# A change to a kernel

A Trainium2 kernel in Tile. Each change is traced through the code before it is run; then its result is given, and at the end why.

## The inputs

From the reference program:

~~~python
D_MODEL = 1024
BATCH = 1
SEQ = 512
DEPTH = 1
DN_HEADS = 8
DN_HEAD_DIM = 128
DN_DIM = DN_HEADS * DN_HEAD_DIM
DN_CHUNK = 64
CONV_WIDTH = 4
SGU_GROUPS = 8
SGU_GROUP_DIM = 128
SGU_DIM = SGU_GROUPS * SGU_GROUP_DIM
SGU_CHUNK = 128
N_GROUPS = 4
EXPERTS_PER_GROUP = 4
N_EXPERTS = N_GROUPS * EXPERTS_PER_GROUP
TOP_K_IN_GROUP = 2
EXPERT_FF = 256
DEEPNORM_ALPHA = (2.0 * DEPTH) ** 0.25
DEEPNORM_BETA = (8.0 * DEPTH) ** -0.25
LN_EPS = 1e-5
NORM_EPS = 1e-6
PROJ_SIZES = (3 * DN_DIM, DN_DIM, DN_HEADS, DN_HEADS, 2 * SGU_DIM, D_MODEL, D_MODEL)
PROJ_DIM = sum(PROJ_SIZES)
kernel_name = "hybrid_deltanet_sgu_hmoe_deepnorm"
_drawn_inputs = setup_inputs
def setup_inputs(seed: int = 0) -> dict:
    key = jax.random.key(seed)
    ks = jax.random.split(key, 24)
    f32 = jnp.float32
    nrm = lambda k, shape, scale: jax.random.normal(k, shape, f32) * scale
    dt = jnp.exp(jax.random.uniform(ks[4], (DEPTH, DN_HEADS), f32,
                                    minval=float(np.log(1e-3)), maxval=float(np.log(1e-1))))
    return {
        "x": nrm(ks[0], (BATCH, SEQ, D_MODEL), 1.0),
        "w_in": nrm(ks[1], (DEPTH, D_MODEL, PROJ_DIM), D_MODEL ** -0.5),
        "conv_w": nrm(ks[2], (DEPTH, CONV_WIDTH, 3 * DN_DIM), CONV_WIDTH ** -0.5),
        "a_log": jnp.log(jax.random.uniform(ks[3], (DEPTH, DN_HEADS), f32, minval=1.0, maxval=16.0)),
        "dt_bias": dt + jnp.log(-jnp.expm1(-dt)),
        "dn_norm_g": 1.0 + nrm(ks[5], (DEPTH, DN_HEAD_DIM), 0.1),
        "w_dn_out": nrm(ks[6], (DEPTH, DN_DIM, D_MODEL), DN_DIM ** -0.5),
        "sgu_ln_g": 1.0 + nrm(ks[7], (DEPTH, SGU_DIM), 0.1),
        "sgu_ln_b": nrm(ks[8], (DEPTH, SGU_DIM), 0.02),
        "spatial_w": nrm(ks[9], (DEPTH, SGU_GROUPS, SGU_CHUNK, SGU_CHUNK), 0.05),
        "spatial_b": 1.0 + nrm(ks[10], (DEPTH, SGU_GROUPS, SGU_CHUNK), 0.1),
        "w_sgu_out": nrm(ks[11], (DEPTH, SGU_DIM, D_MODEL), SGU_DIM ** -0.5),
        "w_out": nrm(ks[12], (DEPTH, D_MODEL, D_MODEL), D_MODEL ** -0.5 * DEEPNORM_BETA),
        "ln1_g": 1.0 + nrm(ks[13], (DEPTH, D_MODEL), 0.1),
        "ln1_b": nrm(ks[14], (DEPTH, D_MODEL), 0.02),
        "router_group_w": nrm(ks[15], (DEPTH, D_MODEL, N_GROUPS), D_MODEL ** -0.5),
        "router_group_b": nrm(ks[16], (DEPTH, N_GROUPS), 0.01),
        "router_expert_w": nrm(ks[17], (DEPTH, D_MODEL, N_EXPERTS), D_MODEL ** -0.5),
        "router_expert_b": nrm(ks[18], (DEPTH, N_EXPERTS), 0.01),
        "expert_w_gate": nrm(ks[19], (DEPTH, N_EXPERTS, D_MODEL, EXPERT_FF), D_MODEL ** -0.5),
        "expert_w_up": nrm(ks[20], (DEPTH, N_EXPERTS, D_MODEL, EXPERT_FF), D_MODEL ** -0.5),
        "expert_w_down": nrm(ks[21], (DEPTH, N_EXPERTS, EXPERT_FF, D_MODEL), EXPERT_FF ** -0.5 * DEEPNORM_BETA),
        "ln2_g": 1.0 + nrm(ks[22], (DEPTH, D_MODEL), 0.1),
        "ln2_b": nrm(ks[23], (DEPTH, D_MODEL), 0.02),
    }
def setup_inputs(seed=0):
    import zlib
    import numpy as np
    out = dict(_drawn_inputs(seed))
    spreads = {}
    factors = {'dn_norm_g': 2.798,
     'sgu_ln_g': 5.025,
     'sgu_ln_b': 45.889,
     'spatial_b': 2.847,
     'router_group_b': 26.886,
     'router_expert_b': 29.559,
     'ln2_b': 2.925}
    for name, (base, spread) in spreads.items():
        noise = np.random.default_rng([zlib.crc32(name.encode()), seed]).standard_normal(out[name].shape)
        drawn = base * np.exp(spread * noise) if base else spread * noise
        out[name] = __import__('jax').numpy.asarray(drawn.astype(out[name].dtype))
    for name, factor in factors.items():
        out[name] = (out[name] * factor).astype(out[name].dtype)
    return out
~~~

## The kernel

This version passes the check below. Parts that the changes do not touch are left out, as marked.

~~~python
import math
from contextlib import ExitStack
import numpy as np
import concourse.bass as bass
import concourse.tile as tile
from concourse import mybir
from concourse._compat import with_exitstack
F32 = mybir.dt.float32
F32R = mybir.dt.float32r
F16 = mybir.dt.float16
BF16 = mybir.dt.bfloat16
I32 = mybir.dt.int32
# ... lines 13 to 15 left out
D = 1024
S = 512
NT = 4
H = 8
KT = 8
NE = 16
FF = 256
ALPHA = 2.0 ** 0.25
LN_EPS = 1e-5
NORM_EPS = 1e-6
NEG = -1e30
CAP = 128
NBLK = S // CAP
COLS = {"q": 0, "k": 1024, "v": 2048, "z": 3072, "ab": 4096, "u": 4112, "vs": 5136, "gdn": 6160, "gsgu": 7184}
@with_exitstack
def body(ctx: ExitStack, tc: tile.TileContext, P: dict, out, dbg=None):
    nc = tc.nc
    dbg = dbg or {}
    V, A, G, T, SP = nc.vector, nc.scalar, nc.gpsimd, nc.tensor, nc.sync
    psA = ctx.enter_context(tc.tile_pool(name="psA", bufs=4, space=bass.MemoryType.PSUM))
    psB = ctx.enter_context(tc.tile_pool(name="psB", bufs=4, space=bass.MemoryType.PSUM))
    dram = ctx.enter_context(tc.tile_pool(name="dram", bufs=1, space=bass.MemoryType.DRAM))
# ... lines 38 to 40 left out
    first = nc.sbuf_base
# ... lines 42 to 52 left out
    def reg(kb, *shape, dt=F32):
        n = int(np.prod(shape))
        o = int(round(kb * 256))
        assert o + n <= n_all, (kb, shape)
        return shaped(place(o, n, dt), shape)
# ... lines 58 to 62 left out
    def pa():
        t = psA.tile([128, 512], F32, name="pa")
        return t
    def pb():
        t = psB.tile([128, 512], F32, name="pb")
        return t
    def v3(ap, b=128):
        return ap.rearrange("p (a b) -> p a b", b=b)
# ... lines 71 to 77 left out
    def cst(*shape, dt=F32, parts=128):
        ap, coff[0] = carve(coff[0], shape, dt, parts)
        return ap
    def temps(kb, limit_kb):
        o = [int(kb * 256)]
        def get(*shape, dt=F32, parts=128):
            ap, o[0] = carve(o[0], shape, dt, parts)
            assert o[0] <= limit_kb * 256, (kb, o)
            return ap
        return get
    et = temps(168, 184)
    jp = et(128, dt=I32)
    G.iota(jp, pattern=[[1, 128]], base=0, channel_multiplier=-1)
    ident = cst(128)
    V.tensor_scalar(ident, jp, 0.0, None, op0=ALU.is_equal)
    def bcast(src_ap, n):
        return bass.AP(tensor=src_ap.tensor, offset=src_ap.offset, ap=[[0, 128], [1, n]])
    def brow(al, src_ap, n):
        t = al(n)
        SP.dma_start(t, bcast(src_ap, n))
        return t
    XR = reg(104, NT, D)
    XHI = regr(0, KT, S)
    XLO = regr(16, KT, S)
    x_in = P["x"][0].rearrange("(i p) d -> p i d", p=128)
    for hh in range(2):
        for i in range(NT):
            SP.dma_start(XR[:, i, hh * 512:hh * 512 + 512], x_in[:, i, hh * 512:hh * 512 + 512])
    w_in = P["w_in"][0]
    K = tc.keep_in_program_order
# ... lines 108 to 110 left out
    def split(raw, lo, hi, eng=V, pin=lambda ins: ins):
        pin(A.activation(hi, raw, AF.Copy))
        pin(eng.tensor_tensor(lo, raw, f_(hi), ALU.subtract))
    def wfetch(src):
        i = wcnt[0]
        wcnt[0] += 1
        raw, lo = both(WRAW[i % 3], KT, 256)
        SP.dma_start(raw, src.rearrange("(k p) n -> p k n", p=128))
        return raw, lo, i
    def wload(src, eng=V, fetched=None):
        raw, lo, i = fetched or wfetch(src)
        hi = regr(WHI[i % 2], KT, 256)
        if fetched is None:
            split(raw, lo, hi, eng)
        else:
            for n in range(2):
                ks = slice(n * KT // 2, (n + 1) * KT // 2)
                split(raw[:, ks], lo[:, ks], hi[:, ks], eng, K)
        return hi, lo
    def wcol(name, cch):
        return w_in[:, COLS[name] + cch * 256:COLS[name] + (cch + 1) * 256]
    wab, wabl = both(183, KT, 16)
    wabh = et(KT, 16, dt=F32R)
    SP.dma_start(wab, w_in[:, COLS["ab"]:COLS["ab"] + 16].rearrange("(k p) n -> p k n", p=128))
    w_k0 = wfetch(wcol("k", 0))
    alog = brow(et, P["a_log"][0], 8)
    dtb = brow(et, P["dt_bias"][0], 8)
    rows = et(128)
    for o, nm in ((0, "conv_w"), (96, "sgu_ln_g"), (104, "sgu_ln_b"), (112, "ln1_g"), (120, "ln1_b")):
        v = P[nm][0]
        v = v.rearrange("j (n c) -> (j n) c", c=128) if nm == "conv_w" else v.rearrange("(n c) -> n c", c=128)
        SP.dma_start(rows[o:o + v.shape[0]], v)
    mixer_only = coff[0]
    ng_b = brow(cst, P["dn_norm_g"][0], 128)
    upper = et(128)
    V.tensor_scalar(upper, jp, 0.0, None, op0=ALU.is_ge)
    ones = cst(128)
    V.memset(ones, 1.0)
    def warm(n):
        p = pb()
        for _ in range(n):
            K(T.matmul(p[:, 0:128], ones, ones, start=True, stop=True))
    warm(8)
    for k in range(KT):
        p = pa()
        for i in range(NT):
            T.transpose(p[:, i * 128:(i + 1) * 128], XR[:, i, k * 128:(k + 1) * 128], ident)
# ... lines 158 to 167 stand in the diff
        for k in range(KT):
            mm3(p, whi[:, k, j * 128:(j + 1) * 128], wlo[:, k, j * 128:(j + 1) * 128],
                XHI[:, k, :] if rh is None else rh(k), XLO[:, k, :] if rl is None else rl(k),
                k == 0, k == KT - 1)
        return p
    def tok_tile(w, i, lh=None, ll=None):
        whi, wlo = w
        p = pa()
        ts = slice(i * 128, (i + 1) * 128)
        for k in range(KT):
            mm3(p[:, :256], (XHI if lh is None else lh)[:, k, ts], (XLO if ll is None else ll)[:, k, ts],
                whi[:, k, :], wlo[:, k, :], k == 0, k == KT - 1)
        return p[:, :256]
    HC = (H, NT)
    split(wab, wabl, wabh, V, K)
    w_k0 = wload(None, V, w_k0)
    p = pa()
    for k in range(KT):
        mm3(p[:16], wabh[:, k, :], wabl[:, k, :], XHI[:, k, :], XLO[:, k, :], k == 0, k == KT - 1)
    p2 = pb()
    T.transpose(p2[:, :128], rows, ident)
    A.activation(colT, p2[:, :128], AF.Copy)
    abT = et(S, parts=16)
    A.activation(abT, p[:16], AF.Copy)
    p = pb()
    pab = p[:, :64].rearrange("p (c a) -> p a c", a=16)
    for i in range(NT):
        T.transpose(p[:, i * 16:(i + 1) * 16], abT[:, i * 128:(i + 1) * 128], ident[:16, :16])
    B8 = lambda ap: ap[:, :, None].to_broadcast([128, H, NT])
    magic = cst(1, dt=I32)
    G.iota(magic, pattern=[[0, 1]], base=0x5f3759df, channel_multiplier=0)
    early = [coff[0]]
    beta = cst(*HC)
    A.activation(beta, pab[:, 8:16], AF.Sigmoid)
    sx, se, su, sl = (et(*HC) for _ in range(4))
    V.tensor_tensor(sx, pab[:, 0:8], B8(dtb), ALU.add)
    A.activation(se, sx, AF.Abs)
    A.activation(se, se, AF.Exp, scale=-1.0)
    V.tensor_scalar(su, se, 1.0, None, op0=ALU.add)
    nega = et(8)
    K(A.activation(nega, alog, AF.Exp))
    A.activation(sl, su, AF.Ln)
    V.tensor_scalar(su, su, 1.0, None, op0=ALU.subtract)
    V.tensor_tensor(su, se, su, ALU.subtract)
    V.tensor_tensor(sl, sl, su, ALU.add)
    V.scalar_tensor_tensor(sl, sx, 0.0, sl, op0=ALU.max, op1=ALU.add)
# ... lines 214 to 217 left out
    p = pb()
    T.matmul(p[:, 0:32], upper, gfl, start=True, stop=True)
    T.matmul(p[:, 32:64], ones, gfl, start=True, stop=True)
# ... lines 221 to 223 left out
    ngc, nG, Gc, GL, kd = (cst(*HC) for _ in range(5))
# ... lines 225 to 228 left out
    V.tensor_tensor(kd, gl, gc, ALU.subtract)
    A.activation(kd, kd, AF.Exp)
    p = pb()
    T.transpose(p[:32, :128], gc.rearrange("p a b -> p (a b)"), ident)
    gcT = et(128, parts=32)
    V.tensor_copy(gcT, p[:32, :128])
    gcd = dram.tile([32, 128], F32, name="gcd")
    SP.dma_start(gcd, gcT)
    QK = reg(136, NT, H, 128)
    DM = QK
    for c in range(NT):
        src = bass.AP(tensor=gcd.tensor, offset=gcd.offset + c * 128, ap=[[0, 128], [NT * 128, H], [1, 128]])
        SP.dma_start(DM[:, c], src)
        G.affine_select(out=DM[:, c], in_=DM[:, c], compare_op=ALU.is_ge, fill=NEG, base=0, pattern=[[0, 8], [1, 128]],
# ... lines 243 to 260 left out
        A.activation(acc, p, AF.Copy, scale=wc(3))
# ... lines 262 to 269 left out
    for cch in range(4):
# ... lines 271 to 329 left out
    V.tensor_scalar(rs, rs, 0.5, None, op0=ALU.mult)
    for cch in range(4):
# ... lines 332 to 346 left out
    for cch in range(4):
# ... lines 348 to 361 left out
        at, xm = AT[:, c, hs], XM[:, c, hs]
# ... lines 363 to 395 left out
        for hh in range(2):
# ... lines 397 to 434 left out
    for cch in range(4):
# ... lines 436 to 444 left out
        V.tensor_scalar(yi, ti, 1, None, op0=ALU.logical_shift_right)
# ... lines 446 to 462 left out
        for hh in range(2):
# ... lines 464 to 470 left out
    for cch in range(4):
# ... lines 472 to 476 left out
    for cch in range(4):
# ... lines 478 to 485 left out
    G.affine_select(out=WSR, in_=WSR, compare_op=ALU.is_ge, fill=0.0, base=0, pattern=[[0, 8], [-1, 128]],
                    channel_multiplier=1)
    for hh in range(2):
# ... lines 489 to 493 left out
    for hh in range(2):
# ... lines 495 to 500 left out
    st, mv = cst(NT, 4, 6), cst(NT, 2)
    lnt, rst, lna, nmr = (cst(NT) for _ in range(4))
    def ln_part(ap, i, n, parts):
        w = D // parts
        V.bn_stats(st[:, i, n], ap[:, n * w:(n + 1) * w])
# ... lines 506 to 537 left out
    YHI = regr(104, 8, S)
    YLO = regr(152, 8, S)
    SIG = [reg(184, S), reg(186, S)]
    YT = [reg(188, S), reg(190, S)]
    HT = reg(120, NT, D)
    for i in range(NT):
        SP.dma_start(HT[:, i, :], x_in[:, i, :])
    for cch in range(4):
# ... lines 546 to 550 left out
        w2 = wload(P["w_dn_out"][0][:, cols])
        for j in range(2):
            p = chan_tile(w2, j, lambda k: OHI[:, :, k], lambda k: OLO[:, :, k])
            V.tensor_tensor(YT[j], p, SIG[j], ALU.mult)
        w3 = wload(wcol("gsgu", cch))
        for j in range(2):
            p = chan_tile(w3, j)
            A.activation(SIG[j], p, AF.Sigmoid)
        w4 = wload(P["w_sgu_out"][0][:, cols])
        for j in range(2):
            n = cch * 2 + j
            p = chan_tile(w4, j, lambda k: GHI[:, k], lambda k: UG[k][1])
            V.tensor_tensor(SIG[j], p, SIG[j], ALU.mult)
            G.tensor_tensor(YT[j], YT[j], SIG[j], ALU.add)
            A.activation(YHI[:, n], YT[j], AF.Copy)
            V.tensor_tensor(YLO[:, n], YT[j], f_(YHI[:, n]), ALU.subtract)
    GR_RAW = [0, 8, 16, 24, 72, 80, 88, 96, 136, 144, 168, 176, 104, 112, 64]
    GR_HI = [56, 32, 40, 48]
    order = []
    for e in range(NE + 1):
        if e < NE:
# ... lines 572 to 575 left out
    def eload(n):
        if n >= len(order):
            return
        e, part = order[n]
        kb = GR_RAW[n % len(GR_RAW)]
        if part < 2:
            raw, lo = both(kb, 4, 512)
            ks = slice(part * 512, part * 512 + 512)
            SP.dma_start(raw[:, :, 0:FF], P["expert_w_gate"][0][e][ks].rearrange("(k p) f -> p k f", p=128))
            SP.dma_start(raw[:, :, FF:512], P["expert_w_up"][0][e][ks].rearrange("(k p) f -> p k f", p=128))
        else:
            raw, lo = both(kb, 2, D)
            SP.dma_start(raw, P["expert_w_down"][0][e].rearrange("(k p) d -> p k d", p=128))
        raws[order[n]] = raw, lo
    def esplit(n, eng=None):
        if n >= len(order):
            return
        e, part = order[n]
        raw, lo = raws[order[n]]
        kb = GR_HI[n % len(GR_HI)]
        hi = regr(kb, 4, 512) if part < 2 else regr(kb, 2, D)
        ready[order[n]] = hi, lo
        halves = (slice(0, 2), slice(2, 4)) if part < 2 else (slice(0, 1), slice(1, 2))
        for s in halves:
            K(A.activation(hi[:, s], raw[:, s], AF.Copy))
        def rest(eng):
            for s in halves:
                K(eng.tensor_tensor(lo[:, s], raw[:, s], f_(hi[:, s]), ALU.subtract))
        if eng == "later":
            return rest
        rest(eng or (V if part < 2 or e > 13 else G))
    LNR = reg(184, 2, D)
    def ln_rows(gname, bname, dst):
        SP.dma_start(dst[:, 0], bcast(P[gname][0], D))
        SP.dma_start(dst[:, 1], bcast(P[bname][0], D))
    ln_rows("ln1_g", "ln1_b", LNR)
    wr = reg(192, KT, 20)
    SP.dma_start(wr[:, :, 0:4], P["router_group_w"][0].rearrange("(k p) n -> p k n", p=128))
    SP.dma_start(wr[:, :, 4:20], P["router_expert_w"][0].rearrange("(k p) n -> p k n", p=128))
    late = temps(early[0] / 256, early[1] / 256)
    rb = late(20)
    SP.dma_start(rb[:, 0:4], bcast(P["router_group_b"][0], 4))
    SP.dma_start(rb[:, 4:20], bcast(P["router_expert_b"][0], 16))
    wrs = late(2, 20)
    wrg = cst(KT, 20)
    V.tensor_tensor(wrg, wr, colT[:, 120:128, None].to_broadcast([128, KT, 20]), ALU.mult)
    V.tensor_reduce(wrs[:, 1], wrg.rearrange("p k n -> p n k"), axis=AX.X, op=ALU.add)
    V.tensor_tensor(wrg, wr, colT[:, 112:120, None].to_broadcast([128, KT, 20]), ALU.mult)
    V.tensor_reduce(wrs[:, 0], wrg.rearrange("p k n -> p n k"), axis=AX.X, op=ALU.add)
    p = pb()
    T.matmul(p[:, 0:40], ones, wrs, start=True, stop=True)
    gsb = late(2, 20)
# ... lines 628 to 651 stand in the diff
    ones_b = late(128, dt=BF16)
    V.memset(ones_b, 1.0)
    iof, irb, pid = late(16), late(128, dt=BF16), late(1)
    G.iota(iof, pattern=[[1, 16]], base=0, channel_multiplier=0, allow_small_or_imprecise_dtypes=True)
    G.iota(irb, pattern=[[1, 128]], base=0, channel_multiplier=0, allow_small_or_imprecise_dtypes=True)
    G.iota(pid, pattern=[[0, 1]], base=0, channel_multiplier=1, allow_small_or_imprecise_dtypes=True)
    below, places = late(4, 4), late(2, 4)
    G.iota(below, pattern=[[1, 4], [-1, 4]], base=0, channel_multiplier=0, allow_small_or_imprecise_dtypes=True)
    V.tensor_scalar(below, below, 0.0, None, op0=ALU.is_gt)
    G.iota(places, pattern=[[1, 2], [1, 4]], base=-3, channel_multiplier=0, allow_small_or_imprecise_dtypes=True)
    eps1 = late(1)
    G.memset(eps1, LN_EPS)
# ... lines 664 to 673 stand in the diff
        A.activation(b, b, AF.Identity, scale=rst[:, i:i + 1], bias=nmr[:, i:i + 1])
# ... lines 675 to 694 stand in the diff
        V.tensor_reduce(ra, cmp, axis=AX.X, op=ALU.add)
        V.tensor_reduce(rb_, cmp.rearrange("p g j k -> p g k j"), axis=AX.X, op=ALU.add)
        V.tensor_tensor(ra, ra, rb_, ALU.subtract)
# ... lines 698 to 754 stand in the diff
            esplit(nxt[0])
            nxt[0] += 1
    NL = 12
    sli, idx, gsl = cst(NT, 2, dt=I32), cst(16, dt=I32), cst(16)
    rke = cst(NE - NL, NT)
    rkv = rke.rearrange("p e i -> p i e")
    def rank_tokens(dst, ro):
        p = pb()
        for i in range(NT):
            for n in range(2):
                for m in range(2):
                    T.matmul(p[:, 0:16], ro[:, i, n], TE[:, i, n, m], start=i + n + m == 0,
                             stop=i == NT - 1 and n + m == 2)
        V.tensor_copy(dst, p[:, 0:16])
    rank_tokens(idx, RO)
    p = pb()
    for i in range(NT):
        T.matmul(p[:, 0:16], ones_b, EA[:, i], start=i == 0, stop=i == NT - 1)
    cmx = rt(1)
    V.tensor_reduce(cmx, p[:, 0:16], axis=AX.X, op=ALU.max)
    cmi = cst(1, dt=I32)
    V.tensor_copy(cmi, cmx)
    XG = [reg(o, D) for o in (184, 188, 192, 160, 164)]
    def gather(e):
        if e < NE:
            return G.indirect_dma_start(out=XG[e % 5], out_offset=None, in_=hD,
                                        in_offset=bass.IndirectOffsetOnAxis(ap=idx[:, e:e + 1], axis=0))
# ... lines 782 to 787 stand in the diff
    V.tensor_tensor(ge, lg[:, :, 0:4], gm[:, :, None].to_broadcast([128, NT, 4]), ALU.subtract)
    A.activation(ge, ge, AF.Exp)
    V.tensor_reduce(pg, ge, axis=AX.X, op=ALU.add)
    V.tensor_scalar(pg, pg, ALPHA, None, op0=ALU.mult)
    ml, e2, t1, eid, s32 = rt(NT, 2), rt(NT), rt(NT), cst(NT, 2), rt(NT, 2, 16)
    V.tensor_tensor(s32, EO, lg[:, :, None, 4:20].to_broadcast([128, NT, 2, 16]), ALU.mult)
    V.tensor_reduce(ml, s32, axis=AX.X, op=ALU.add)
    V.tensor_tensor(e2, ml[:, :, 1], ml[:, :, 0], ALU.subtract)
    A.activation(e2, e2, AF.Exp)
    V.scalar_tensor_tensor(t1, e2, 1.0, pg, op0=ALU.add, op1=ALU.mult)
    V.reciprocal(gt[:, :, 0], t1)
# ... lines 799 to 885 stand in the diff
    V.scalar_tensor_tensor(slf, eid, float(CAP), rk2, op0=ALU.mult, op1=ALU.add)
    V.scalar_tensor_tensor(slf, ovr, float(ZROW), slf, op0=ALU.mult, op1=ALU.add)
    V.tensor_scalar(sli, slf, float(ZROW), None, op0=ALU.min)
    rs4 = cst(NT, NE - NL, 2)
    V.tensor_tensor(rs4.rearrange("p i e n -> p i n e"), EO[:, :, :, NL:NE],
                    rk2[:, :, :, None].to_broadcast([128, NT, 2, NE - NL]), ALU.mult)
    V.tensor_reduce(rkv, rs4, axis=AX.X, op=ALU.add)
    V.scalar_tensor_tensor(rkv, EA[:, :, NL:NE], -1.0, rkv, op0=ALU.add, op1=ALU.add)
    XGH, XGL = regr(152, KT, 128), regr(156, KT, 128)
    SGB, FHH = cst(FF), cst(2, 128, dt=F32R)
    FHL = carve(mixer_only, (2, 128), F32R)[0]
    yD = dram.tile([ZROW + 1, D], F32, name="yD")
    Y_LAST = [(regr(o, D), regr(o + 4, D)) for o in (136, 144, 168, 176)]
    OHT = [regr(o, S) for o in (188, 190, 192, 194)]
    def turn(e, hh):
        if e >= NE:
            return
        p = pb()
        for u in range(4):
            k = hh * 4 + u
            K(T.transpose(p[:, u * 128:(u + 1) * 128], XG[e % 5][:, k * 128:(k + 1) * 128], ident))
        hs = slice(hh * 4, hh * 4 + 4)
        K(A.activation(XGH[:, hs], v3(p), AF.Copy))
        K(V.tensor_tensor(XGL[:, hs], v3(p), f_(XGH[:, hs]), ALU.subtract))
    pgu = {}
    used = [0]
    def kmm3(*args):
        K(T.matmul(args[0], args[1], args[3], start=args[5], stop=False))
        K(T.matmul(args[0], args[1], args[4], start=False, stop=False))
        K(T.matmul(args[0], args[2], args[3], start=False, stop=args[6]))
    def gate_up(e, part):
        if e >= NE:
            return
        if part == 0:
            pgu[e] = pa()
        wh, wl = ready[(e, part)]
        for k in range(4):
            kk = part * 4 + k
            kmm3(pgu[e], XGH[:, kk], XGL[:, kk], wh[:, k], wl[:, k], kk == 0, kk == KT - 1)
        used[0] += 1
        eload(used[0] - 1 + len(GR_RAW))
    def down(e, n):
        wh, wl = ready[(e, 2)]
        p = pa()
        ns = slice(n * 512, (n + 1) * 512)
        for f in range(2):
            kmm3(p, FHH[:, f], FHL[:, f], wh[:, f, ns], wl[:, f, ns], f == 0, f == 1)
        if n == 1:
            used[0] += 1
            eload(used[0] - 1 + len(GR_RAW))
        w_ = gsl[:, e:e + 1]
        yo = XG[(e + 2) % 5]
        if e >= NL:
            yh, yl = Y_LAST[e - NL]
            K(A.activation(yh[:, ns], p, AF.Copy, scale=w_))
            K(V.scalar_tensor_tensor(yl[:, ns], p, w_, f_(yh[:, ns]), op0=ALU.mult, op1=ALU.subtract))
        elif n == 0:
            K(V.tensor_scalar(yo[:, ns], p, w_, None, op0=ALU.mult))
        else:
            K(A.activation(yo[:, ns], p, AF.Copy, scale=w_))
            SP.dma_start(yD[e * CAP:(e + 1) * CAP], yo)
    def swiglu(e):
        if e < NE:
            K(A.activation(SGB, pgu[e][:, 0:FF], AF.Silu))
            K(V.tensor_tensor(SGB, SGB, pgu[e][:, FF:512], ALU.mult))
    acc = {}
    def rows_of_last(i, n, ms, pool=pb):
        if ms[0] == 0:
            acc[i, n] = pool()
        for m in ms:
            for y in Y_LAST[m]:
                K(T.matmul(acc[i, n], OHT[m][:, i * 128:(i + 1) * 128], y[:, n * 512:(n + 1) * 512],
                           start=m == 0 and y is Y_LAST[m][0], stop=m == NE - NL - 1 and y is Y_LAST[m][1]))
    EPS2 = LN_EPS / ALPHA ** 2
    eps2 = cst(1)
    G.memset(eps2, EPS2)
# ... lines 962 to 974 stand in the diff
    turn(1, 1)
    swiglu(0)
    splits()
    rkD = dram.tile([(NE - NL) * NT, 128], F32, name="rkD")
    p = pb()
    T.transpose(p[:(NE - NL) * NT, :128], rke.rearrange("p e i -> p (e i)"), ident)
    rkT = cst(128, parts=(NE - NL) * NT)
    A.activation(rkT, p[:(NE - NL) * NT, :128], AF.Copy)
    SP.dma_start(rkD, rkT)
    for e in range(NE):
        gate_up(e + 1, 0)
        if e < NE - 2:
            splits()
        p = pb()
        for f in range(2):
            K(T.transpose(p[:, f * 128:(f + 1) * 128], SGB[:, f * 128:(f + 1) * 128], ident))
        K(A.activation(FHH, v3(p[:, 0:256]), AF.Copy))
        K(V.tensor_tensor(FHL, v3(p[:, 0:256]), f_(FHH), ALU.subtract))
        turn(e + 2, 0)
        if e == NE - 1:
            rows_of_last(1, 0, (0, 1))
        gate_up(e + 1, 1)
        splits()
        turn(e + 2, 1)
        gather(e + 5)
        if e == NL - 2:
            OHR = reg(24, NE - NL, NT, 128)
            SP.dma_start(OHR, bass.AP(tensor=rkD.tensor, offset=rkD.offset,
                                      ap=[[0, 128], [NT * 128, NE - NL], [128, NT], [1, 128]]))
        swiglu(e + 1)
        splits()
        down(e, 0)
        down(e, 1)
        if e == NE - 2:
            rows_of_last(0, 0, (0, 1))
            rows_of_last(0, 1, (0, 1))
        if e == NL:
            YG = [[reg(o + 4 * n, D) for n in range(2)] for o in (72, 80, 88, 96)]
            for i in range(NT):
                for n in range(2):
                    K(G.indirect_dma_start(out=YG[i][n], out_offset=None, in_=yD,
                                           in_offset=bass.IndirectOffsetOnAxis(ap=sli[:, i, n:n + 1], axis=0)))
            for i in range(NT):
                for n in range(2):
                    K(G.tensor_tensor(HT[:, i], HT[:, i], YG[i][n], ALU.add))
        if e == NL:
            for m in range(NE - NL):
                K(V.tensor_scalar(OHT[m], OHR[:, m].rearrange("p i t -> p (i t)"), pid, None, op0=ALU.is_equal))
        if e == NE - 3:
            LNR2 = reg(160, 2, D)
            ln_rows("ln2_g", "ln2_b", LNR2)
    out_v = out.rearrange("b (i p) d -> p (b i) d", p=128)
    lsm, lnm, lss, lsd = cst(NT, 2), cst(NT), cst(NT), cst(NT)
    K(A.activation(lsd[:, 0:1], eps2, AF.Sqrt))
    JUNK = reg(32, NT, D)
    def total(i):
        for n in range(2):
            h_ = HT[:, i, n * 512:(n + 1) * 512]
            K(V.scalar_tensor_tensor(h_, acc[i, n], 1.0, h_, op0=ALU.mult, op1=ALU.add, accum_out=lsm[:, i, n:n + 1]))
        K(V.tensor_scalar(lnm[:, i:i + 1], lsm[:, i, 0:1], lsm[:, i, 1:2], -1.0 / D, op0=ALU.add, op1=ALU.mult))
        K(A.activation(JUNK[:, i], HT[:, i], AF.Square, bias=lnm[:, i:i + 1], accum_out=lss[:, i:i + 1]))
        K(A.activation(lsd[:, i:i + 1], lss[:, i:i + 1], AF.Sqrt, scale=1.0 / D, bias=eps2))
    def inv_std(i):
        c = slice(i, i + 1)
        K(V.tensor_scalar(lnt[:, c], lss[:, c], -0.5 / D, -0.5 * EPS2, op0=ALU.mult, op1=ALU.add))
        K(V.reciprocal(rst[:, c], lsd[:, c]))
        K(V.tensor_scalar(lna[:, c], rst[:, c], rst[:, c], lnt[:, c], op0=ALU.mult, op1=ALU.mult))
        K(V.tensor_scalar(rst[:, c], lna[:, c], 1.5, rst[:, c], op0=ALU.add, op1=ALU.mult))
        K(V.tensor_tensor(nmr[:, c], lnm[:, c], rst[:, c], ALU.mult))
    def half1(i, w):
        a = HT[:, i, 0:w]
        K(V.scalar_tensor_tensor(a, a, lnm[:, i:i + 1], LNR2[:, 0, 0:w], op0=ALU.add, op1=ALU.mult))
    def half2(i, w):
        a, b = HT[:, i, 0:w], HT[:, i, w:D]
        K(A.activation(b, b, AF.Identity, scale=rst[:, i:i + 1], bias=nmr[:, i:i + 1]))
        K(V.scalar_tensor_tensor(a, a, rst[:, i:i + 1], LNR2[:, 1, 0:w], op0=ALU.mult, op1=ALU.add))
        K(G.tensor_tensor(b, b, LNR2[:, 0, w:D], ALU.mult))
# ... lines 1052 to 1091 left out
~~~

## The check

Each version is built for the chip and then run in the instruction-level simulator with its race detector on. The run must end, and the outputs must be finite and agree with the reference within bounds. A version can fail by a data race, a semaphore race, a deadlock, NaN or inf, wrong values, a read of memory that it has not written, or a refusal by the build. The simulator fills memory that was never written with NaN and refuses most reads of bytes that still belong to an earlier tile. Tile gives a tile its slot at its first write; tiles of one tag take their slots in the order in which the code first writes them, while other ready work may be reordered; a deadlock over slots is found when the kernel is built.

## Change 1, to the kernel above

~~~diff
--- before.py
+++ after.py
@@ -158,10 +158,10 @@
         K(A.activation(XHI[:, k, :], p, AF.Copy))
         K(V.tensor_tensor(XLO[:, k, :], p, f_(XHI[:, k, :]), ALU.subtract))
     colT = cst(128)
-    def mm3(o, lh, ll, rh, rl, first, last):
-        T.matmul(o, lh, rh, start=first, stop=False)
-        T.matmul(o, lh, rl, start=False, stop=False)
-        T.matmul(o, ll, rh, start=False, stop=last)
+    def mm3(o, lh, ll, rh, rl, first, last, pin=lambda ins: ins):
+        pin(T.matmul(o, lh, rh, start=first, stop=False))
+        pin(T.matmul(o, lh, rl, start=False, stop=False))
+        pin(T.matmul(o, ll, rh, start=False, stop=last))
     def chan_tile(w, j, rh=None, rl=None):
         whi, wlo = w
         p = pa()
@@ -628,24 +628,33 @@
     V.tensor_copy(gsb[:, 0], p[:, 0:20])
     V.tensor_tensor(gsb[:, 1], p[:, 20:40], rb, ALU.add)
     wo = P["w_out"][0]
-    def out_tile(w, cch, i):
-        p = tok_tile(w, i, YHI, YLO)
-        hc = HT[:, i, cch * 256:(cch + 1) * 256]
-        V.scalar_tensor_tensor(hc, hc, ALPHA, p, op0=ALU.mult, op1=ALU.add)
-        ln_part(HT[:, i], i, cch, 4)
-    for cch in (0, 1):
-        w = wload(wo[:, cch * 256:(cch + 1) * 256])
-        for i in range(NT):
-            out_tile(w, cch, i)
-    w2 = wload(wo[:, 512:768])
-    w3 = wload(wo[:, 768:1024])
+    wq, po = {}, {}
+    def out_half(cch, i, hh):
+        whi, wlo = wq[cch]
+        if hh == 0:
+            po[cch, i] = pa()
+        p = po[cch, i][:, 0:256]
+        ts = slice(i * 128, (i + 1) * 128)
+        for k in range(hh * 4, hh * 4 + 4):
+            mm3(p, YHI[:, k, ts], YLO[:, k, ts], whi[:, k], wlo[:, k], k == 0, k == KT - 1, K)
+        if hh == 1:
+            hc = HT[:, i, cch * 256:(cch + 1) * 256]
+            V.scalar_tensor_tensor(hc, hc, ALPHA, p, op0=ALU.mult, op1=ALU.add)
+            ln_part(HT[:, i], i, cch, 4)
+    for cch in range(4):
+        wq[cch] = wload(wo[:, cch * 256:(cch + 1) * 256])
+        if cch < 2:
+            for i in range(NT):
+                for hh in range(2):
+                    out_half(cch, i, hh)
     for n in range(12):
         eload(n)
     hD = dram.tile([S, D], F32, name="hD")
     lg = late(NT, 20)
     lgT = late(128, parts=20)
     lgb = late(20)
-    jp2 = late(128, dt=I32)
+    rt = temps(48, 54)
+    jp2 = rt(128, dt=I32)
     G.iota(jp2, pattern=[[1, 128]], base=0, channel_multiplier=-1)
     upper_s = late(128, dt=BF16)
     V.tensor_scalar(upper_s, jp2, 0.0, None, op0=ALU.is_gt)
@@ -664,10 +673,9 @@
     lns = late(NT)
     A.activation(lns[:, 0:1], eps1, AF.Sqrt)
     PT = [reg(192 + n, 2, 128) for n in range(4)]
-    rt = temps(48, 54)
     RO = reg(54, NT, 2, 128, dt=BF16)
     EO, EA, rk2 = cst(NT, 2, 16), cst(NT, 16, dt=BF16), cst(NT, 2)
-    TE = rt(NT, 2, 2, 16, dt=BF16)
+    TE = late(NT, 2, 2, 16, dt=BF16)
     cmp, ra, rb_, oh2, s16 = rt(5, 4, 4), rt(5, 4), rt(5, 4), rt(2, 5, 4), rt(16)
     def normalize(i, w):
         a, b = HT[:, i, 0:w], HT[:, i, w:D]
@@ -675,20 +683,49 @@
         G.tensor_tensor(b, b, LNR[:, 0, w:D], ALU.mult)
         G.tensor_tensor(b, b, LNR[:, 1, w:D], ALU.add)
         V.scalar_tensor_tensor(a, a, rst[:, i:i + 1], LNR[:, 1, 0:w], op0=ALU.mult, op1=ALU.add)
-    def logits_part(i, cch, plg):
+    ptc, plg, ptl = [0], {}, {}
+    def transposes(i, cch):
         p = pb()
         for u in range(2):
             k = cch * 2 + u
-            T.transpose(p[:, u * 128:(u + 1) * 128], HT[:, i, k * 128:(k + 1) * 128], ident)
-        A.activation(PT[cch], v3(p[:, 0:256]), AF.Copy)
+            K(T.transpose(p[:, u * 128:(u + 1) * 128], HT[:, i, k * 128:(k + 1) * 128], ident))
+        ptl[i, cch] = PT[ptc[0] % 4]
+        ptc[0] += 1
+        A.activation(ptl[i, cch], v3(p[:, 0:256]), AF.Copy)
+    def logits_part(i, cch):
+        if cch == 0:
+            plg[i] = pa()
         for u in range(2):
             k = cch * 2 + u
-            T.matmul(plg[:20, :128], wrg[:, k, :], PT[cch][:, u], start=k == 0, stop=k == KT - 1)
+            K(T.matmul(plg[i][:20, :128], wrg[:, k, :], ptl[i, cch][:, u], start=k == 0, stop=k == KT - 1))
+        if cch == 3:
+            A.activation(lgT, plg[i][:20, :128], AF.Copy)
     def rank_one_hot(ro, rk, i):
         for n in range(2):
             V.tensor_scalar(ro[:, i, n], irb, rk[:, i, n:n + 1], None, op0=ALU.is_equal)
-    def route(i):
-        lj = lg[:, i].rearrange("p (g j) -> p g j", j=4)
+    def finish(i):
+        w = 384 if i < NT - 1 else 704
+        plt = pb()
+        K(T.transpose(plt[:, :20], lgT, ident[:20, :20]))
+        c = slice(i, i + 1)
+        V.bn_aggr(mv[:, i], st[:, i, 0:4])
+        A.activation(lns[:, c], mv[:, i, 1:2], AF.Sqrt, bias=eps1)
+        V.tensor_scalar(lnt[:, c], mv[:, i, 1:2], -0.5, -0.5 * LN_EPS, op0=ALU.mult, op1=ALU.add)
+        a, b = HT[:, i, 0:w], HT[:, i, w:D]
+        V.scalar_tensor_tensor(a, a, mv[:, i, 0:1], LNR[:, 0, 0:w], op0=ALU.subtract, op1=ALU.mult)
+        V.reciprocal(rst[:, c], lns[:, c])
+        V.tensor_scalar(lna[:, c], rst[:, c], rst[:, c], lnt[:, c], op0=ALU.mult, op1=ALU.mult)
+        V.tensor_scalar(rst[:, c], lna[:, c], 1.5, rst[:, c], op0=ALU.add, op1=ALU.mult)
+        V.scalar_tensor_tensor(nmr[:, c], mv[:, i, 0:1], -1.0, rst[:, c], op0=ALU.mult, op1=ALU.mult)
+        A.activation(b, b, AF.Identity, scale=rst[:, i:i + 1], bias=nmr[:, i:i + 1])
+        G.tensor_tensor(b, b, LNR[:, 0, w:D], ALU.mult)
+        G.tensor_tensor(b, b, LNR[:, 1, w:D], ALU.add)
+        V.scalar_tensor_tensor(a, a, rst[:, i:i + 1], LNR[:, 1, 0:w], op0=ALU.mult, op1=ALU.add)
+        stored[i] = SP.dma_start(hD[i * 128:(i + 1) * 128], HT[:, i])
+        V.scalar_tensor_tensor(lgb, gsb[:, 0], nmr[:, i:i + 1], gsb[:, 1], op0=ALU.mult, op1=ALU.add)
+        V.scalar_tensor_tensor(lg[:, i], plt[:, :20], rst[:, i:i + 1], lgb, op0=ALU.mult, op1=ALU.add)
+        gj = lambda ap: ap.rearrange("p (g j) -> p g j", j=4)
+        lj = gj(lg[:, i])
         full = [128, 5, 4, 4]
         V.tensor_tensor(cmp, lj[:, :, None, :].to_broadcast(full), lj[:, :, :, None].to_broadcast(full), ALU.is_ge)
         V.tensor_tensor(cmp, cmp, below[:, None].to_broadcast(full), ALU.mult)
@@ -698,57 +735,31 @@
         V.tensor_tensor(oh2, ra[:, None].to_broadcast([128, 2, 5, 4]),
                         places[:, :, None].to_broadcast([128, 2, 5, 4]), ALU.is_le)
         goh = oh2[:, 0, 0, :, None].to_broadcast([128, 4, 4])
-        gj = lambda ap: ap.rearrange("p (g j) -> p g j", j=4)
         V.tensor_tensor(gj(EA[:, i]), oh2[:, 1, 1:5], goh, ALU.mult)
         V.tensor_tensor(gj(EO[:, i, 0]), oh2[:, 0, 1:5], goh, ALU.mult)
         V.tensor_tensor(EO[:, i, 1], EA[:, i], EO[:, i, 0], ALU.subtract)
+    def ranks(i):
         p = pb()
         for m in range(i + 1):
-            T.matmul(p[:, 0:16], upper_s if m == i else ones_b, EA[:, m], start=m == 0, stop=m == i)
+            K(T.matmul(p[:, 0:16], upper_s if m == i else ones_b, EA[:, m], start=m == 0, stop=m == i))
         for n in range(2):
             V.scalar_tensor_tensor(s16, EO[:, i, n], 1.0, p[:, 0:16], op0=ALU.mult, op1=ALU.mult,
                                    accum_out=rk2[:, i, n:n + 1])
+        rank_one_hot(RO, rk2, i)
         V.tensor_scalar(TE[:, i, :, 0], EO[:, i], float(128 * i), None, op0=ALU.mult)
         V.tensor_scalar(TE[:, i, :, 1], EO[:, i], pid, None, op0=ALU.mult)
-        rank_one_hot(RO, rk2, i)
-    def finish(i, plg):
-        w = 640
-        A.activation(lgT, plg[:20, :128], AF.Copy)
-        p = pb()
-        T.transpose(p[:, :20], lgT, ident[:20, :20])
-        c = slice(i, i + 1)
-        V.bn_aggr(mv[:, i], st[:, i, 0:4])
-        A.activation(lns[:, c], mv[:, i, 1:2], AF.Sqrt, bias=eps1)
-        V.tensor_scalar(lnt[:, c], mv[:, i, 1:2], -0.5, -0.5 * LN_EPS, op0=ALU.mult, op1=ALU.add)
-        a = HT[:, i, 0:w]
-        V.scalar_tensor_tensor(a, a, mv[:, i, 0:1], LNR[:, 0, 0:w], op0=ALU.subtract, op1=ALU.mult)
-        V.reciprocal(rst[:, c], lns[:, c])
-        V.tensor_scalar(lna[:, c], rst[:, c], rst[:, c], lnt[:, c], op0=ALU.mult, op1=ALU.mult)
-        V.tensor_scalar(rst[:, c], lna[:, c], 1.5, rst[:, c], op0=ALU.add, op1=ALU.mult)
-        V.scalar_tensor_tensor(nmr[:, c], mv[:, i, 0:1], -1.0, rst[:, c], op0=ALU.mult, op1=ALU.mult)
-        normalize(i, w)
-        SP.dma_start(hD[i * 128:(i + 1) * 128], HT[:, i])
-        V.scalar_tensor_tensor(lgb, gsb[:, 0], nmr[:, i:i + 1], gsb[:, 1], op0=ALU.mult, op1=ALU.add)
-        V.scalar_tensor_tensor(lg[:, i], p[:, :20], rst[:, i:i + 1], lgb, op0=ALU.mult, op1=ALU.add)
-        route(i)
-    later = []
-    for i in (0, 1):
-        out_tile(w2, 2, i)
-    for i in range(NT):
-        if i == 2:
-            out_tile(w2, 2, 2)
-            out_tile(w2, 2, 3)
-        if i == 3:
-            esplit(0, V)
-        plg = pb()
-        for cch in range(3):
-            logits_part(i, cch, plg)
-        out_tile(w3, 3, i)
-        logits_part(i, 3, plg)
-        finish(i, plg)
-    for n in range(12, len(GR_RAW)):
-        eload(n)
-    later = esplit(1, "later")
+    stored = {}
+    for step in """c20a c20b c21a t00 c21b l00 t01 c22a l01 t02 c22b l02 t10 c30a l10 t11 c30b l11 t12 c31a t03 l12
+                   c31b l03 t20 c32a f0 t13 l20 t21 c32b l13 l21 t22 c23a f1 t23 l22 r0 c23b l23 t30 c33a f2 l30 t31
+                   r1 c33b l31 t32 l32 t33 r2 l33 f3 r3""".split():
+        kind, v = step[0], [int(x) for x in step[1:3] if x.isdigit()]
+        if kind == "c":
+            out_half(v[0], v[1], int(step[3] == "b"))
+        else:
+            {"t": transposes, "l": logits_part, "f": finish, "r": ranks}[kind](*v)
+    eload(12)
+    with tc.issue_after(stored[NT - 1].ins):
+        eload(13)
     nxt = [2]
     def splits(n=1):
         for _ in range(n):
@@ -782,6 +793,8 @@
     gather(0)
     second = gather(1)
     warm(8)
+    esplit(0, V)
+    later = esplit(1, "later")
     gt = cst(NT, 2)
     ge, pg, gm = rt(NT, 4), rt(NT), rt(NT)
     V.tensor_reduce(gm, lg[:, :, 0:4], axis=AX.X, op=ALU.max)
@@ -799,87 +812,12 @@
     V.tensor_tensor(gt[:, :, 1], gt[:, :, 0], e2, ALU.mult)
     V.tensor_tensor(s32, EO, iof[:, None, None, :].to_broadcast([128, NT, 2, 16]), ALU.mult)
     V.tensor_reduce(eid, s32, axis=AX.X, op=ALU.add)
-    yO = dram.tile([(NBLK - 1) * NE * CAP, D], F32, name="yO")
-    iD = dram.tile([NE * (NBLK - 1), CAP, 1], I32, name="iD")
-    with tc.issue_after(second.ins):
-        most = nc.values_load(cmi[0:1, 0:1], min_val=0, max_val=S,
-                              skip_runtime_bounds_check_because="a count of tokens")
-    gto = cst(NT, 2)
-    with tc.If(most > CAP):
-        OW, OX, OXT, OY = reg(40, 2048), reg(160, D), reg(164, KT, 128), reg(160, D)
-        OS, OFT = reg(164, FF), reg(165, FF)
-        ORO = reg(164, NT, 2, 128, dt=BF16)
-        oidx, ork, oi = cst(NBLK - 1, 16, dt=I32), cst(NT, 2), cst(1, dt=I32)
-        V.tensor_scalar(gto, rk2, float(CAP), None, op0=ALU.is_ge)
-        V.tensor_tensor(gto, gt, gto, ALU.mult)
-        for b in range(1, NBLK):
-            V.tensor_scalar(ork, rk2, float(CAP * b), None, op0=ALU.subtract)
-            for i in range(NT):
-                rank_one_hot(ORO, ork, i)
-            rank_tokens(oidx[:, b - 1], ORO)
-            SP.dma_start(iD.rearrange("(e b) p o -> p b (e o)", b=NBLK - 1)[:, b - 1], oidx[:, b - 1])
-        with tc.For_i(0, NE, 1) as eo:
-            wex = lambda nm, r: P[nm][0][bass.ds(eo, 1)].rearrange("o (k p) f -> p (o k) f", p=128)[:, r]
-            for b in range(1, NBLK):
-                SP.dma_start(oi, iD[bass.ds(eo * (NBLK - 1) + (b - 1), 1)].rearrange("b p o -> p (b o)"))
-                G.indirect_dma_start(out=OX, out_offset=None, in_=hD,
-                                     in_offset=bass.IndirectOffsetOnAxis(ap=oi[:, 0:1], axis=0))
-                for hh in range(2):
-                    p = pb()
-                    for u in range(4):
-                        k = hh * 4 + u
-                        T.transpose(p[:, u * 128:(u + 1) * 128], OX[:, k * 128:(k + 1) * 128], ident)
-                    V.tensor_copy(OXT[:, hh * 4:hh * 4 + 4], v3(p))
-                p = pa()
-                OGU = OW.rearrange("p (k f) -> p k f", f=512)
-                for hh in range(2):
-                    ks = slice(hh * 4, hh * 4 + 4)
-                    SP.dma_start(OGU[:, :, 0:FF], wex("expert_w_gate", ks))
-                    SP.dma_start(OGU[:, :, FF:512], wex("expert_w_up", ks))
-                    for k in range(4):
-                        T.matmul(p, OXT[:, hh * 4 + k], OGU[:, k], start=hh + k == 0, stop=hh * 4 + k == KT - 1)
-                A.activation(OS, p[:, 0:FF], AF.Silu)
-                V.tensor_tensor(OS, OS, p[:, FF:512], ALU.mult)
-                p = pb()
-                for f in range(2):
-                    T.transpose(p[:, f * 128:(f + 1) * 128], OS[:, f * 128:(f + 1) * 128], ident)
-                V.tensor_copy(OFT, p[:, 0:256])
-                OD = OW.rearrange("p (k d) -> p k d", d=D)
-                SP.dma_start(OD, wex("expert_w_down", slice(0, 2)))
-                for n in range(2):
-                    p = pa()
-                    ns = slice(n * 512, (n + 1) * 512)
-                    for f in range(2):
-                        T.matmul(p, OFT[:, f * 128:(f + 1) * 128], OD[:, f, ns], start=f == 0, stop=f == 1)
-                    V.tensor_copy(OY[:, ns], p)
-                SP.dma_start(yO[bass.ds(eo * ((NBLK - 1) * CAP) + (b - 1) * CAP, CAP)], OY)
-        osl, oslf = cst(NT, 2, dt=I32), cst(NT, 2)
-        V.tensor_scalar(oslf, rk2, float(-CAP), 0.0, op0=ALU.add, op1=ALU.max)
-        V.scalar_tensor_tensor(oslf, eid, float((NBLK - 1) * CAP), oslf, op0=ALU.mult, op1=ALU.add)
-        V.tensor_copy(osl, oslf)
-        for i in range(NT):
-            for n in range(2):
-                G.indirect_dma_start(out=OX, out_offset=None, in_=yO,
-                                     in_offset=bass.IndirectOffsetOnAxis(ap=osl[:, i, n:n + 1], axis=0))
-                V.scalar_tensor_tensor(HT[:, i], OX, gto[:, i, n:n + 1], HT[:, i], op0=ALU.mult, op1=ALU.add)
-    A.activation(gto[:, 0, 0:1], ones[:, 0:1], AF.Copy)
-    warm(3)
-    later2 = esplit(2, "later")
-    nxt[0] = 3
     GE, GB = cst(NT, 2, 16), cst(NT, 2, 3, 16, dt=BF16)
     V.tensor_tensor(GE, EO, gt[:, :, :, None].to_broadcast([128, NT, 2, 16]), ALU.mult)
     for n in range(3):
         V.tensor_copy(GB[:, :, :, n], GE)
         if n < 2:
             V.tensor_tensor(GE, GE, GB[:, :, :, n], ALU.subtract)
-    p = pb()
-    for i in range(NT):
-        for n in range(2):
-            T.matmul(p[:, 0:48], RO[:, i, n], GB[:, i, n].rearrange("p a b -> p (a b)"),
-                     start=i + n == 0, stop=i == NT - 1 and n == 1)
-    V.tensor_copy(gsl, p[:, 0:16])
-    V.tensor_tensor(gsl, gsl, p[:, 16:32], ALU.add)
-    V.tensor_tensor(gsl, gsl, p[:, 32:48], ALU.add)
     ZROW = NL * CAP
     slf, ovr = cst(NT, 2), cst(NT, 2)
     V.tensor_scalar(ovr, rk2, float(CAP), None, op0=ALU.is_ge)
@@ -962,13 +900,86 @@
     G.memset(SGB[0:1], 0.0)
     for n in range(4):
         SP.dma_start(yD[ZROW:ZROW + 1, n * 256:(n + 1) * 256], SGB[0:1])
-    for e in range(2, 5):
-        gather(e)
+    gather(2)
     turn(0, 0)
     turn(0, 1)
     later(V)
-    later2(V)
     gate_up(0, 0)
+    p = pb()
+    for i in range(NT):
+        for n in range(2):
+            T.matmul(p[:, 0:48], RO[:, i, n], GB[:, i, n].rearrange("p a b -> p (a b)"),
+                     start=i + n == 0, stop=i == NT - 1 and n == 1)
+    V.tensor_copy(gsl, p[:, 0:16])
+    V.tensor_tensor(gsl, gsl, p[:, 16:32], ALU.add)
+    V.tensor_tensor(gsl, gsl, p[:, 32:48], ALU.add)
+    yO = dram.tile([(NBLK - 1) * NE * CAP, D], F32, name="yO")
+    iD = dram.tile([NE * (NBLK - 1), CAP, 1], I32, name="iD")
+    most = nc.values_load(cmi[0:1, 0:1], min_val=0, max_val=S,
+                          skip_runtime_bounds_check_because="a count of tokens")
+    gto = cst(NT, 2)
+    with tc.If(most > CAP):
+        OW, OX, OXT, OY = reg(40, 2048), reg(160, D), reg(164, KT, 128), reg(160, D)
+        OS, OFT = reg(164, FF), reg(165, FF)
+        ORO = reg(164, NT, 2, 128, dt=BF16)
+        oidx, ork, oi = cst(NBLK - 1, 16, dt=I32), cst(NT, 2), cst(1, dt=I32)
+        V.tensor_scalar(gto, rk2, float(CAP), None, op0=ALU.is_ge)
+        V.tensor_tensor(gto, gt, gto, ALU.mult)
+        for b in range(1, NBLK):
+            V.tensor_scalar(ork, rk2, float(CAP * b), None, op0=ALU.subtract)
+            for i in range(NT):
+                rank_one_hot(ORO, ork, i)
+            rank_tokens(oidx[:, b - 1], ORO)
+            SP.dma_start(iD.rearrange("(e b) p o -> p b (e o)", b=NBLK - 1)[:, b - 1], oidx[:, b - 1])
+        with tc.For_i(0, NE, 1) as eo:
+            wex = lambda nm, r: P[nm][0][bass.ds(eo, 1)].rearrange("o (k p) f -> p (o k) f", p=128)[:, r]
+            for b in range(1, NBLK):
+                SP.dma_start(oi, iD[bass.ds(eo * (NBLK - 1) + (b - 1), 1)].rearrange("b p o -> p (b o)"))
+                G.indirect_dma_start(out=OX, out_offset=None, in_=hD,
+                                     in_offset=bass.IndirectOffsetOnAxis(ap=oi[:, 0:1], axis=0))
+                for hh in range(2):
+                    p = pb()
+                    for u in range(4):
+                        k = hh * 4 + u
+                        T.transpose(p[:, u * 128:(u + 1) * 128], OX[:, k * 128:(k + 1) * 128], ident)
+                    V.tensor_copy(OXT[:, hh * 4:hh * 4 + 4], v3(p))
+                p = pa()
+                OGU = OW.rearrange("p (k f) -> p k f", f=512)
+                for hh in range(2):
+                    ks = slice(hh * 4, hh * 4 + 4)
+                    SP.dma_start(OGU[:, :, 0:FF], wex("expert_w_gate", ks))
+                    SP.dma_start(OGU[:, :, FF:512], wex("expert_w_up", ks))
+                    for k in range(4):
+                        T.matmul(p, OXT[:, hh * 4 + k], OGU[:, k], start=hh + k == 0, stop=hh * 4 + k == KT - 1)
+                A.activation(OS, p[:, 0:FF], AF.Silu)
+                V.tensor_tensor(OS, OS, p[:, FF:512], ALU.mult)
+                p = pb()
+                for f in range(2):
+                    T.transpose(p[:, f * 128:(f + 1) * 128], OS[:, f * 128:(f + 1) * 128], ident)
+                V.tensor_copy(OFT, p[:, 0:256])
+                OD = OW.rearrange("p (k d) -> p k d", d=D)
+                SP.dma_start(OD, wex("expert_w_down", slice(0, 2)))
+                for n in range(2):
+                    p = pa()
+                    ns = slice(n * 512, (n + 1) * 512)
+                    for f in range(2):
+                        T.matmul(p, OFT[:, f * 128:(f + 1) * 128], OD[:, f, ns], start=f == 0, stop=f == 1)
+                    V.tensor_copy(OY[:, ns], p)
+                SP.dma_start(yO[bass.ds(eo * ((NBLK - 1) * CAP) + (b - 1) * CAP, CAP)], OY)
+        osl, oslf = cst(NT, 2, dt=I32), cst(NT, 2)
+        V.tensor_scalar(oslf, rk2, float(-CAP), 0.0, op0=ALU.add, op1=ALU.max)
+        V.scalar_tensor_tensor(oslf, eid, float((NBLK - 1) * CAP), oslf, op0=ALU.mult, op1=ALU.add)
+        V.tensor_copy(osl, oslf)
+        for i in range(NT):
+            for n in range(2):
+                G.indirect_dma_start(out=OX, out_offset=None, in_=yO,
+                                     in_offset=bass.IndirectOffsetOnAxis(ap=osl[:, i, n:n + 1], axis=0))
+                V.scalar_tensor_tensor(HT[:, i], OX, gto[:, i, n:n + 1], HT[:, i], op0=ALU.mult, op1=ALU.add)
+    A.activation(gto[:, 0, 0:1], ones[:, 0:1], AF.Silu)
+    for e in range(3, 5):
+        gather(e)
+    splits()
+    eload(14)
     turn(1, 0)
     splits()
     gate_up(0, 1)
~~~

### Trace

1. Hunks in order.
- `mm3` gains `pin`; no new buffer.
- `out_tile` becomes `out_half`, with one `pa()` tile `po[cch,i]` per two halves, pinned by `K`; the weights stay in `wq`.
- `rt = temps(48, 54)` moves up, `jp2` goes from `late` to `rt`, and `TE` goes from `rt` to `late`.
- `logits_part` splits into `transposes` (psB, `PT[ptc % 4]`) and `logits_part` (`plg` now from psA, with the `lgT` copy).
- `finish` absorbs `normalize` and the first half of `route`, with `w` 384 or 704; `ranks` is the second half.
- A step string sets the order. `eload(12)` and `eload(13)` follow; `eload(14)` moves later.
- `esplit(0, V)` and `esplit(1, "later")` move after `gather(1)`.
- The `tc.If` block and the `gsl` matmuls move after `gate_up(0, 0)`. `warm(3)` and `later2` go, the trailing Copy becomes Silu, and gathers 3 and 4 follow the `If`.

2. Step string, completeness. c: 20, 21, 22, 23, 30, 31, 32, 33 each appear with a before b. t and l: all sixteen of each. Does `t(i,cch)` follow `c(cch,i)b`? t02 after c20b, t12 after c21b, t03 after c30b, t13 after c31b, t22 after c22b, t23 after c32b, t32 after c23b, t33 after c33b. Chunks 0 and 1 finish in the `wload` loop. f0 follows l03, f1 l13, f2 l23, f3 l33, so the normalisation in place comes after the tile's four transposes and four `ln_part` calls. r0 to r3 each follow their f, so `EA[:, m]` for m ≤ i is written. `start=k == 0` falls in half a and `stop` in half b, on a tile of its own.

3. `WHI[i % 2]` gives chunks 2 and 3 different hi buffers, and `WRAW[i % 3]` different lo buffers. Chunk 2 overwrites chunk 0's hi after its last matmul was traced.

4. `PT` rotation. Transposes in order: t00→0, t01→1, t02→2, t10→3, t11→0, t12→1, t03→2, t20→3, t13→0, t21→1, t22→2, t23→3, t30→0, t31→1, t32→2, t33→3. Is a slot rewritten before its reader? t11 follows l00, t12 l01, t03 l02, t20 l10, t13 l11, t21 l12, t22 l03, t23 l20, t30 l13, t31 l21, t32 l22, t33 l23. Every reuse comes after the read.

5. `lgT` is one buffer: l03 writes, f0 reads; l13, f1; l23, f2; l33, f3. The pairs alternate without overlap.

6. psA, four slots, with PE order pinned by `K`. First writes: po20, po21, plg0, po22, po30, plg1, po31, po32, plg2, po23, po33, plg3. At c30a, po20 and po21 are done. At l10 the open tiles are plg0, po30, plg1. At c31a they are plg0, plg1, po31, and po30's VectorE read waits only on c30b. At l20, plg0 was read at l03; plg1, po32 and plg2 are open. At most three are held open by later PE work, and each release rests on earlier PE work. psB tiles (transpose, `plt`, ranks) are read within their own step. No slot cycle forms here.

7. `pgu[0]` is an accumulation group opened by `gate_up(0, 0)` before the `If` and closed after it. It holds one psA slot. The body's `pa()` tiles use the other three, one at a time, and live tiles do not share a bank. The Trainium skill, PSUM — Partial Sum Buffer, states that a start matmul clears the written-bits only in its own bank, so `pgu[0]` keeps accumulating. `acc` tiles come later.

8. Overlaps with the `If` body: `OW` 40–48 KB, `OX`/`OY` 160–164, `OXT`/`OS`/`OFT`/`ORO` 164–168. `XG` is at 184, 188, 192, 160, 164. Gathers 0, 1, 2 land outside; gathers 3 and 4 hit 160 and 164 and are traced after the `If`. `XGH`/`XGL` span 152–160. `GR_HI = [56, 32, 40, 48]`: esplit 0 fills 56–64, esplit 1 fills 32–40, esplit 2 fills 40–48. With `nxt = [2]` and `nxt[0] = 3` removed, the first `splits()` after the `If` performs esplit 2, clear of `OW`. The number of splits matches the old sequence, where `later2` did this one.

9. esplit 3 writes 48–56, over `rt` (48–54) and `RO` (54–56; 4·2·128 bf16 is 2 KB). It runs after `turn(1, 0)`. `RO` is last read by the `gsl` matmuls before the `If`. The `If` reads `TE`, now in `late`, and `gt`, `rk2`, `eid` from `cst`. `jp2` in `rt` is an iota over 48–48.5 KB; `temps` advances, so `cmp` and the rest sit after it. What last occupies 48 KB and the values of `WRAW`/`WHI` are left out; `rt` already wrote there while w2 and w3 were live.

10. Space. `rt` gains 512 bytes and loses 512 (`TE`: 4·2·2·16·2 bytes); `late` does the reverse. Both totals are unchanged. The `cst` calls are the same set in another order.

11. Weight ring. `eload(12)`, `(13)` write 104 and 112, over `YHI` (104–120), traced after c33b. `issue_after(stored[3].ins)` ties SP DMAs to an earlier SP DMA, whose own inputs do not depend on them. `eload(14)` writes 64 and is traced after the `If`. `gate_up(0, 0)` now issues `eload(15)` before it, into `GR_RAW[0]` = 0, after its matmuls read that lo half. esplit 14 comes many experts later, so `raws` is filled in time. The two loads touch different bytes.

12. Reads of `HT` around the `If`. The body adds into `HT` after `hD` was stored; gathers read `hD` only. `gt` and `eid` are written before. `gsl` is written before `down(0, 0)`. `later(V)` writes lo for part 1, first read by `gate_up(0, 1)`. `XG[2]` is also `yo` of `down(0)`, after `turn(2, ·)` as before.

13. New operands. `values_load` without `issue_after` still reads `cmi`, written by `V.tensor_copy(cmi, cmx)`. Silu of `ones[:, 0:1]` into `gto` is finite and never read afterwards. In `finish`, `a` and `b` split at 384 or 704 and cover D; both use the formula (x − mean)·rstd·g + b. GpSimd touches SBUF only. `lg[:, i]` has one PSUM input, `plt`. `stored = {}` is defined before the first call of `finish`. The removed `warm(3)` carried no wait on data.

14. Weighing. No traced step leads to a failure. The riskiest new access is the PSUM group `pgu[0]` held open across `tc.If`, together with `XG[3]`, `XG[4]` and the esplit 2 buffer sharing bytes with the body. These are closed by `pgu[e] = pa()` owning its bank and by `for e in range(3, 5): gather(e)` and `splits()` standing after the block. A slot deadlock at build is the remaining possibility, and step 6 finds none. The forecast is a pass.

Verdict before the run: it passes the check (chance of passing: 77 in 100).

### Result

The version deadlocked.

~~~text
DeadlockException: Deadlock detected!
Tile pa_5599 (needed by I-5474, BassTileConditionalBlock from kernel.py::921) is waiting for a slot of tag 'pa' (without tag= or offset=, a tile's tag is its name) of pool 'psA' (bufs=4); only 1 of that tag's slots is held (by pa_5435), but this control-flow block can't start until as many are free as its body uses.
If the tiles on a line above must be live at the same time, raise bufs= for their tag or give some of them another tag.
  line 1099, in kernel: with tile.TileContext(nc) as tc:
~~~

## Trying a fix

The message says that the conditional block needs a psA slot for `pa_5599` while `pa_5435` holds one, and that the block cannot start until as many are free as its body uses. The body traces nine `pa()` tiles (three in each of three passes over `b`), so it asks for all four of `bufs=4`. `pa_5435` is likely `pgu[0]`: `gate_up(0, 0)` opens it before `with tc.If(most > CAP):`, and `gate_up(0, 1)` and `swiglu(0)` finish it only after. Those wait behind the block, and the block waits for them. Moving the `If` below `gate_up(0, 0)` set this off; step 7 counted three slots as enough. A repair has to take the body off psA. Every psB tile traced before the `If` is read before it, whereas moving `gate_up(0, 0)` back would undo the change.

~~~diff
--- before.py
+++ after.py
@@ -944,5 +944,5 @@
                         T.transpose(p[:, u * 128:(u + 1) * 128], OX[:, k * 128:(k + 1) * 128], ident)
                     V.tensor_copy(OXT[:, hh * 4:hh * 4 + 4], v3(p))
-                p = pa()
+                p = pb()
                 OGU = OW.rearrange("p (k f) -> p k f", f=512)
                 for hh in range(2):
@@ -961,5 +961,5 @@
                 SP.dma_start(OD, wex("expert_w_down", slice(0, 2)))
                 for n in range(2):
-                    p = pa()
+                    p = pb()
                     ns = slice(n * 512, (n + 1) * 512)
                     for f in range(2):
~~~

The body then asks for no psA slot, so `pgu[0]` may stay open across it. It already used `pb()` for ranks and transposes; now six psB tiles per pass rotate through four slots, each evacuated before the pass ends. All psB tiles traced before the block end without it, the last being the `gsl` sums, and no `acc` tile is open yet. Both pools give a 128 by 512 bank. A second fault hidden behind the build stop is the main risk; a pass is likelier. Chance of passing: 82 in 100.

The patched version passed the check.

The build now completes and the check passes, so an open `pgu[0]` does not stop the block; the patched version was not run on a chip. The patch cures the fault for the check and keeps the change's order, giving up only the body's psA slots. Three wordings of the try are false. "Every psB tile" is read is false, since `warm` tiles are never read. "Would undo the change" is false, since that move reverses one part. "A repair has to take the body off psA" is too strong, since a body that used no more than the three free psA slots could also start.

## Why change 1 failed

Before the change the `If` stood ahead of `gate_up(0, 0)`, with no `pa` tile live across it.

On a chip. The build stops while the instructions are being ordered, so no program exists and nothing reaches a chip.

The trace in hindsight. Step 7 visited the right place and closed it wrongly: "The body's `pa()` tiles use the other three, one at a time". It assumed that the block can start because the slots inside a `tc.If` are taken and freed tile by tile, and then tested only the written-bits of the held bank. The body's `pa()` calls were never counted, though the printed loops allow it. More calls than free slots, with the held tile's readers after the block, were enough to leave the suspicion open.

Step 14 repeated the error. It called `pgu[0]` closed by "`pgu[e] = pa()` owning its bank" and cleared a slot deadlock because "step 6 finds none", though step 6 counted only the step string, not the block. The counts in steps 2, 4, 8, 9 and 10 hold on recount, and those lines stand in the patched version.

To carry over. When work is moved across a control-flow block such as `tc.If`, list every pool tile that is first written before the block and still read or written after it, and count the body's tiles of the same tag. As the message puts it, the block can't start until as many of the tag's slots are free as its body uses, so where the body asks for all of `bufs`, as here, a single held slot can deadlock the build.
